# A change to a kernel

A Trainium2 kernel in raw Bass. Each change is traced through the code before it is run; then its result is given, and at the end why.

## The inputs

From the reference program:

~~~python
D_MODEL = 1024
BATCH = 1
SEQ = 1024
DEPTH = 2
N_MIXERS = 2
EPS = 1e-6
A_HEADS = 8
A_HEAD_DIM = D_MODEL // A_HEADS
A_KEY_DIM = A_HEADS * A_HEAD_DIM
A_VAL_DIM = A_HEADS * A_HEAD_DIM
A_QKV_DIM = 2 * A_KEY_DIM + A_VAL_DIM
A_IN_DIM = A_QKV_DIM + A_VAL_DIM + 2 * A_HEADS
CONV_WIDTH = 4
CHUNK = 64
B_HEADS = 8
B_HEAD_DIM = D_MODEL // B_HEADS
B_WIDTH = B_HEADS * B_HEAD_DIM
B_IN_DIM = 4 * B_WIDTH
Q_BLOCK = 128
N_A_LAYERS = (DEPTH + 1) // 2
N_B_LAYERS = DEPTH // 2
kernel_name = 'hybrid_gated_deltanet_stick_breaking'
_drawn_inputs = setup_inputs
def setup_inputs(seed: int = 0) -> dict:
    key = jax.random.key(seed)
    ks = jax.random.split(key, 14)
    f32 = jnp.float32
    x = jax.random.normal(ks[0], (BATCH, SEQ, D_MODEL), f32)
    norm_w = 1.0 + 0.02 * jax.random.normal(ks[1], (DEPTH, D_MODEL), f32)
    a_w_in = jax.random.normal(ks[2], (N_A_LAYERS, D_MODEL, A_IN_DIM), f32) * D_MODEL ** -0.5
    a_conv_w = jax.random.normal(ks[3], (N_A_LAYERS, CONV_WIDTH, A_QKV_DIM), f32) * CONV_WIDTH ** -0.5
    a_a_log = jnp.log(jax.random.uniform(ks[4], (N_A_LAYERS, A_HEADS), f32, 1.0, 16.0))
    dt = jnp.exp(jax.random.uniform(ks[5], (N_A_LAYERS, A_HEADS), f32, np.log(1e-3), np.log(1e-1)))
    a_dt_bias = dt + jnp.log(-jnp.expm1(-dt))
    a_o_norm = 1.0 + 0.02 * jax.random.normal(ks[6], (N_A_LAYERS, A_HEAD_DIM), f32)
    a_w_out = jax.random.normal(ks[7], (N_A_LAYERS, A_VAL_DIM, D_MODEL), f32) * A_VAL_DIM ** -0.5
    b_w_in = jax.random.normal(ks[8], (N_B_LAYERS, D_MODEL, B_IN_DIM), f32) * D_MODEL ** -0.5
    b_w_out = jax.random.normal(ks[9], (N_B_LAYERS, B_WIDTH, D_MODEL), f32) * B_WIDTH ** -0.5
    final_norm_w = 1.0 + 0.02 * jax.random.normal(ks[10], (D_MODEL,), f32)
    return {'x': x, 'norm_w': norm_w, 'a_w_in': a_w_in, 'a_conv_w': a_conv_w, 'a_a_log': a_a_log,
            'a_dt_bias': a_dt_bias, 'a_o_norm': a_o_norm, 'a_w_out': a_w_out,
            'b_w_in': b_w_in, 'b_w_out': b_w_out, 'final_norm_w': final_norm_w}
def setup_inputs(seed=0):
    import zlib
    import numpy as np
    out = dict(_drawn_inputs(seed))
    spreads = {}
    factors = {}
    for name, (base, spread) in spreads.items():
        noise = np.random.default_rng([zlib.crc32(name.encode()), seed]).standard_normal(out[name].shape)
        drawn = base * np.exp(spread * noise) if base else spread * noise
        out[name] = __import__('jax').numpy.asarray(drawn.astype(out[name].dtype))
    for name, factor in factors.items():
        out[name] = (out[name] * factor).astype(out[name].dtype)
    return out
~~~

## The kernel

This version passes the check below. Parts that the changes do not touch are left out, as marked.

~~~python
from contextlib import ExitStack
from math import log
import concourse.bass as bass
from concourse import mybir
ALU = mybir.AluOpType
ACT = mybir.ActivationFunctionType
F32 = mybir.dt.float32
F32R = mybir.dt.float32r
P = 128
D = 1024
T = 1024
KB = D // P
NC = T // P
H = 8
HALF = 512
# ... lines 16 to 35 left out
HOME = 5
# ... lines 37 to 46 left out
    def __init__(self, handle, per, credit=0):
        self.handle, self.per, self.credit = handle, per, credit
    def wait(self, eng, rnd, n):
        eng.wait_ge(self.handle, (rnd + self.credit) * self.per + n)
def build(nc, x, norm_w, a_w_in, a_conv_w, a_a_log, a_dt_bias, a_o_norm, a_w_out,
          b_w_in, b_w_out, final_norm_w, out):
    V, A, G, PE = nc.vector, nc.scalar, nc.gpsimd, nc.tensor
    resid = nc.dram_tensor("resid", (2, KB, P, T), F32).ap()
    o_rows = nc.dram_tensor("o_rows", (EARLY, P, 2, T), F32).ap()
    b_rows = nc.dram_tensor("b_rows", (H - 1, P, 2, T), F32).ap()
# ... lines 57 to 62 left out
    with ExitStack() as ctx:
        def sb(name, shape, dt=F32, stack=ctx):
            return stack.enter_context(nc.sbuf_tensor(name, shape, dt))
        def sem(name):
            return ctx.enter_context(nc.semaphore(name))
        psum = ctx.enter_context(nc.psum_tensor("psum", [P, 8, HALF], F32))
        u_hi = sb("u_hi", [P, KB, T], F32R)
        o_mem = ExitStack()
        o_raw = sb("o_raw", [P, H, T], stack=o_mem)
# ... lines 72 to 81 stand in the diff
        w_hi = sb("w_hi", [P, 2, KB, P], F32R)
        w_lo = sb("w_lo", [P, 2, KB, P], F32R)
# ... lines 84 to 88 left out
        rsb = sb("rsb", [P, T])
        rs_tok = sb("rs_tok", [P, NC])
        NORM_COL, ONORM_COL = 96, 120
        late_mem = ExitStack()
        late = sb("late", [P, KB - HOME, T], stack=late_mem)
        def xT(cb):
            return home[:, cb, :] if cb < HOME else late[:, cb - HOME, :]
        square_mem = ExitStack()
        sq = sb("sq", [P, 2, T], stack=square_mem)
# ... lines 98 to 147 left out
        after = sb("after", [P, P], F32R, delta_mem)
# ... lines 149 to 168 left out
        delta_mem.close()
        late_mem.close()
        attn_mem = ExitStack()
        def sa(name, shape):
            return sb(name, shape, stack=attn_mem)
        soft = sa("soft", [P, 2, T])
        stick = sa("stick", [P, 2, T])
        aT = sa("aT", [P, 2, NC, P])
        b_raw = sa("b_raw", [P, 4, T])
        row_mem = ExitStack()
        o_row = sb("o_row", [P, 2, T], stack=row_mem)
        row_mem.close()
        o_part = sb("o_part", [P, 2, T], F32R, attn_mem)
        w_sum = sa("w_sum", [P, 2, KB // 2, P])
        t_hi = sb("t_hi", [P, 3, KB // 2, HALF], F32R, attn_mem)
        t_mem = ExitStack()
        t_raw = sb("t_raw", [P, 3, KB // 2, HALF], stack=t_mem)
        t_mem.close()
        t_lo = sb("t_lo", [P, 3, KB // 2, HALF], F32R, attn_mem)
        w_raw_b = sa("w_raw_b", [P, 2, KB, P])
# ... lines 189 to 194 stand in the diff
        phase = sem("phase")
        x_in = [sem(f"x_in{i}") for i in range(KB)]
# ... lines 197 to 201 left out
        res_out, late_in = sem("res_out"), sem("late_in")
        o_out, o_back = [sem(f"o_out{i}") for i in range(2)], [sem(f"o_back{i}") for i in range(H - 1)]
        b_out, bo_hi, bo_lo = [sem(f"b_out{i}") for i in range(2)], sem("bo_hi"), sem("bo_lo")
# ... lines 205 to 262 left out
        osum_ready = sig("osum_ready", 2)
        oln_done = sig("oln_done", 2)
# ... lines 265 to 271 stand in the diff
        vt_done = sig("vt_done", 2)
        sc_ready = sig("sc_ready", NC)
        mask_done = sig("mask_done", NC)
        soft_a = sig("soft_a", NC)
# ... lines 276 to 296 left out
        TAIL = [("out", cb) for cb in range(KB)] + [("again", cb) for cb in range(2, KB)]
        SEQ += TAIL
        NUMBER = {key: n for n, key in enumerate(SEQ)}
# ... lines 300 to 312 left out
        def tiles(t, key):
            slot = buffer(key)
# ... lines 315 to 345 left out
        def split_hi(key):
# ... lines 347 to 354 left out
            A.activation(hi_tiles(key), raw_tiles(key), ACT.Copy).then_inc(hi_done, 1)
        def split_lo(key):
            G.wait_ge(hi_done, NUMBER[key] + 1)
            G.tensor_tensor(lo_tiles(key), raw_tiles(key), hi_tiles(key).bitcast(F32),
                            ALU.subtract).then_inc(lo_done, 1)
# ... lines 360 to 403 left out
        GROUP = 3 * KB // 2
        PAIR = 7 * GROUP
# ... lines 406 to 412 left out
        def ring(t, f):
            slot = (f // 2 + NUMBER["last", 0]) % 2
# ... lines 415 to 432 left out
        def factor_hi(f):
# ... lines 434 to 442 left out
            A.activation(ring(w_hi, f), left(f), ACT.Copy).then_inc(s_hi, 1)
        def factor_sums(p):
# ... lines 445 to 450 left out
            G.tensor_tensor(w_sum[:, 1], w_sum[:, 0], raw[:, 0, low], ALU.subtract).then_inc(s_made, 1)
            G.tensor_tensor(raw[:, 1, low], raw[:, 0, low], raw[:, 1, low], ALU.subtract).then_inc(s_made, 1)
        def factor_lo(f):
            G.wait_ge(s_hi, f + 1)
            G.tensor_tensor(ring(w_lo, f), left(f), ring(w_hi, f).bitcast(F32), ALU.subtract).then_inc(s_lo, 1)
            if f >= 4 and ORDER[(f - 4) % 7] == "p2":
                G.wait_ge(s_lo, f + 1)
                G.tensor_tensor(left(f), left(f), w_sum[:, 1], ALU.subtract).then_inc(s_made, 1)
# ... lines 459 to 483 left out
        def pair_products(p, first, last):
            for m in range(first, last):
                g, j, part = m // GROUP, m % GROUP // 3, m % 3
                name, f = ORDER[g], first_of(p) + g
                if j == 0 and part == 0:
                    PE.wait_ge(s_lo, f + 1)
                    if name in ("p2", "p5"):
                        PE.wait_ge(pair_act, 2 * p + (3 if name == "p2" else 4))
                    elif name in ("p7", "p4", "p3"):
                        PE.wait_ge(pair_dve, 5 * p - 5 + {"p7": 1, "p4": 2, "p3": 3}[name])
                    elif p > 1:
                        PE.wait_ge(pair_dve, 5 * p - 5 - (1 if name == "p1" else 0))
                    else:
                        PE.wait_ge(pair_act, 3 if name == "p1" else 4)
                if p == 1 and part == 0:
                    if (name, j) in LO_DVE:
                        PE.wait_ge(ub_lo_dve, LO_DVE.index((name, j)) + 1)
                    else:
                        PE.wait_ge(ub_lo_pool, LO_POOL.index((name, j)) + 1)
                mm = PE.matmul(pair_bank(p, name), ring((w_hi, w_hi, w_lo)[part], f)[:, j],
                               right(*((u_hi, t_hi), (u_lo, t_lo), (u_hi, t_hi))[part], name, j),
                               start=name in STARTS and j == 0 and part == 0, stop=j == KB // 2 - 1 and part == 2,
                               skip_group_check=name not in STARTS)
                if j == KB // 2 - 1 and part == 2:
                    mm.then_inc(pair_ready, 1)
# ... lines 509 to 517 left out
        def tail_group(key):
            PE.wait_ge(lo_done, NUMBER["out", key[1]] + 1)
            PE.wait_ge(proj_taken, FIRST["out", 0] + (1, 3)[key[1] - 2] if key in TAIL[2:4] else FIRST[key] - 1)
            tail_products(key, FIRST[key], half_range(int(key[0] == "again")), range(KB)).then_inc(proj_ready, 1)
        SECOND_BANKS = (3, 5)
# ... lines 523 to 525 left out
        def second_block(half, first, last):
            if first == 0 and last > 0:
                PE.wait_ge(lo_done, NUMBER["out", 1] + 1)
            for k in range(first, last):
                for part in range(3):
                    mm = PE.matmul(psum[:, SECOND_BANKS[half]], (w_hi, w_hi, w_lo)[part][:, buffer(("out", 1)), k],
                                   (u_hi, u_lo, u_hi)[part][:, k, half_range(half)],
                                   start=k == 0 and part == 0, stop=k == KB - 1 and part == 2)
            if first < last == KB:
# ... lines 535 to 540 stand in the diff
        for t in range(H - 2):
            FILLS[t] = ([("z", t)] + [(part, t + 2) for part in "qkv"], 0, in_all(SLOT_FILL))
# ... lines 543 to 550 left out
        def fill(t, s, skip=0, stop=None):
            blocks, first, last = fill_range(t, s)
            if stop is not None:
                last = min(last, first + stop)
            first = min(last, first + skip)
            for key in blocks:
                size = 6 * heads_of(key)
                lo, hi = max(first, 0), min(last, size)
                if lo < hi:
                    products(key, lo, hi)
                first, last = first - size, last - size
        def ended(t, s):
            blocks, first, last = fill_range(t, s)
            ends = []
            for key in blocks:
# ... lines 566 to 569 left out
                first, last = first - size, last - size
# ... lines 571 to 581 left out
        def half_range(half):
            return slice(half * HALF, (half + 1) * HALF)
        STEP_AT = [sum(sum(STEP_FILL, ())[:n]) for n in range(2 * NC + 1)]
        class Fill:
            def __init__(self, run, unit):
                self.run, self.unit, self.done = run, unit, 0
            def to(self, products_before):
# ... lines 589 to 591 left out
        Q_BLOCKS = list(range(NC - 1, -1, -1))
# ... lines 593 to 599 left out
        def banks(n):
            return psum[:, n:n + 2, :].rearrange("p a b -> p (a b)")
# ... lines 602 to 611 left out
        def _(sp):
# ... lines 613 to 629 left out
            for k in range(HOME, KB):
                sp.dma_start(resid[0, k], xT(k)).then_inc(res_out, 16)
            load_w(sp, ("k", 0), of_a(("k", 0)))
            sp.wait_ge(res_out, 16 * (KB - HOME))
# ... lines 634 to 639 left out
            def store_o(t, half):
                sp.wait_ge(oa_lo, 2 * t + half + 1)
                sp.dma_start(o_rows[t, :, :, half_range(half)], o_part_a[:, :, :].bitcast(F32)).then_inc(o_out[half], 16)
# ... lines 643 to 667 left out
            for k in range(HOME, KB):
                sp.dma_start(xT(k), resid[0, k]).then_inc(late_in, 16)
            for cb in range(HOME + 1, KB):
                load_next(("early", cb))
            for i in range(2):
                load_w(sp, ("last", i), wao_v[:, EARLY:H, i * HALF:(i + 1) * HALF])
            def load_pair(p):
# ... lines 675 to 681 left out
                for i, col in enumerate(((0, D), (3 * D, 2 * D))[p % 2]):
                    sp.dma_start(raw_of(p)[:, i], wb_v[:, :, col + h * P:col + (h + 1) * P]).then_inc(pair_in[p % 2], 16)
            def store_b(h, part_no):
                half = 1 - part_no
                sp.wait_ge(bo_lo, 2 * h + part_no + 1)
                sp.dma_start(b_rows[h][:, :, half_range(half)], o_part[:, :, half_range(half)].bitcast(F32)).then_inc(b_out[half], 16)
            def load_b(k):
                for half in range(2):
                    sp.wait_ge(b_out[half], 16 * (k + 1))
                for i, part in enumerate((u_lo, u_hi)):
                    sp.dma_start(part[:, k, :].bitcast(F32), b_rows[k][:, i]).then_inc(o_back[k], 16)
            load_pair(0)
            load_pair(1)
            for k in range(KB):
                sp.wait_ge(proj_taken, LAST_GROUP + KB + k + 1)
                sp.dma_start(resid[1, k], xT(k)).then_inc(res_out, 16)
            load_pair(2)
            load_pair(3)
            for h in range(H - 1):
                for part_no in range(2):
                    if h < H - 2:
                        load_pair(2 * h + 4 + part_no)
# ... lines 704 to 719 left out
            sc_ready.wait(sp, H - 1, NC)
# ... lines 721 to 736 left out
        def _(pool):
# ... lines 738 to 790 left out
            def decay_sums(h, n):
# ... lines 792 to 794 left out
                G.tensor_tensor(sumT[:, n], upto[:, :].unsqueeze(1).broadcast_to((P, NC, P)),
                                g_parts[:, n].bitcast(F32)[:, h, :].unsqueeze(2).broadcast_to((P, NC, P)),
                                ALU.mult).then_inc(sum_in.handle, 1)
# ... lines 798 to 848 left out
            def input_lo(name, first=0, last=HALF_KB):
                for j in range(first, last):
                    pool.wait_ge(ub_hi, HI_ORDER.index((name, j)) + 1)
                    src = b12[:, j] if name == "p4" else right(o_raw, t_raw, name, j)
                    G.tensor_tensor(right(u_lo, t_lo, name, j), src, right(u_hi, t_hi, name, j).bitcast(F32),
                                    ALU.subtract).then_inc(ub_lo_pool, 1)
# ... lines 855 to 871 left out
            def scale_gate(h):
# ... lines 873 to 877 left out
                G.tensor_tensor(b_raw[:, 2], b_raw[:, 2], rsb[:, :], ALU.mult).then_inc(gn_done.handle, 1)
# ... lines 879 to 893 left out
        def _(act):
# ... lines 895 to 899 left out
            def input_hi(name, j):
                dst, src, scale = right(u_hi, t_hi, name, j), right(o_raw, t_raw, name, j), 1.0
# ... lines 902 to 915 left out
                A.activation(dst, src, ACT.Copy, scale=scale).then_inc(ub_hi, 1)
# ... lines 917 to 924 left out
            def b_square_late(cb):
# ... lines 926 to 929 left out
                A.activation(late_square(cb), xT(cb)[:, half_range(1)], ACT.Square).then_inc(b_sq, 1)
            def u_upper(cb):
                act.wait_ge(xt_ready, cb + 1)
                A.activation(u_hi[:, cb, :], turned(cb), ACT.Copy, scale=cols[:, NORM_COL + cb:NORM_COL + cb + 1]
                             ).then_inc(u_hi_done, 1)
            def inverse_rms(rnd):
                act.wait_ge(nsum_ready, rnd + 1)
                A.activation(rsb[:, :], banks(2), ACT.Ln, bias=eps_d[:, 0:1], scale=1.0 / D).then_inc(nln_done, 1)
                act.wait_ge(nln_done, rnd + 1)
                A.activation(rsb[:, :], rsb[:, :], ACT.Exp, scale=-0.5).then_inc(nrs_done, 1)
            def output_upper(h, part_no):
                t = half_range(1 - part_no)
                bo_done.wait(act, h, part_no + 1)
                A.activation(o_part[:, 1, t], o_row[:, 0, t], ACT.Copy).then_inc(bo_hi, 1)
            def take(key, half, dst):
                act.wait_ge(proj_ready, FIRST[key] + half + 1)
                A.activation(dst, psum[:, half], ACT.Copy).then_inc(proj_taken, 1)
            A.preload_act_table_set(LN_EXP)
            act.wait_ge(cols_done, 1)
            for cb in range(KB):
                u_upper(cb)
                square(0, cb)
                if cb in ACT_HOME:
                    A.activation(xT(cb), turned(cb), ACT.Copy).then_inc(xt_act, 1)
# ... lines 954 to 958 left out
            for half in range(2):
                take("gate", half, gate_T[:, half_range(half)])
# ... lines 961 to 969 left out
            A.activation(gtmp[:, 2], gtmp[:, 1], ACT.Abs).then_inc(gate_act, 1)
# ... lines 971 to 975 left out
            A.activation(g_parts[:, 0], graw[:, :, :], ACT.Copy).then_inc(graw_hi, 1)
# ... lines 977 to 982 left out
            def square_kq(h, n):
# ... lines 984 to 992 left out
                A.activation(sq_hi[:, n], sq_kq[n], ACT.Copy).then_inc(sq_hi_done.handle, 1)
                if turn_of(h, n) == 1:
                    A.preload_act_table_set(LN_EXP)
            def silu_conv(h, s):
                convs.wait(act, h, 4 * s + 4)
                A.activation(conv[:, s], conv[:, s], ACT.Silu).then_inc(silu_kq.handle, 1)
            def silu_vz(t):
                if t + 1 < H:
                    convs.wait(act, t + 1, 12)
                    A.activation(conv[:, 2], conv[:, 2], ACT.Silu).then_inc(silu_v.handle, 1)
                if t >= 0:
# ... lines 1004 to 1006 left out
                    A.activation(z_s[:, :], raw[:, 1 if t < H - 1 else 0, 3:], ACT.Silu).then_inc(silu_z.handle, 1)
# ... lines 1008 to 1025 left out
            def stored_hi(t, half):
# ... lines 1027 to 1031 left out
                A.activation(o_part_a[:, 0], o_gated[:, :], ACT.Copy).then_inc(oa_hi, 1)
            def recur(t, s):
                n = s // 3
                if s % 3 == 1:
                    vn_ready.wait(act, t, n + 1)
                    A.activation(v_new[:, :], psum[:, 2, P:2 * P], ACT.Copy).then_inc(vn_done.handle, 1)
# ... lines 1038 to 1043 left out
            def prepare(h, s):
# ... lines 1045 to 1055 left out
                if s == 2:
                    for n, (dst, bk) in enumerate(((flat(decT[:, c]), 6), (eg, 4))):
                        args_ready.wait(act, h, n + 1)
                        A.activation(dst, banks(bk), ACT.Exp).then_inc(dec_ready.handle, 1)
# ... lines 1060 to 1065 left out
                for l in range(1, LEVELS):
                    if s == LEVEL_AT[l] - 1:
                        if l < LEVELS - 1:
                            for g in range(2):
# ... lines 1070 to 1073 left out
                                A.activation(packed(inv_first[:, g], l), columns(half_of(invT[:, h % 2], g), l, 0),
                                             ACT.Copy).then_inc(inv_ev[g].handle, 1)
                        for g in range(2):
                            inv_mm[g].wait(act, h, 3 * l - 2)
                            if l < LEVELS - 1:
                                A.activation(inv[0:SIDE, g], psum[0:SIDE, 4 + 2 * g].rearrange("p (i c) -> p i c", i=4),
                                             ACT.Copy).then_inc(inv_ev[g].handle, 1)
# ... lines 1081 to 1142 left out
            def take_plain(g):
                act.wait_ge(pair_ready, g + 1)
                A.activation(b_raw[:, g % 2, half_range(g // 2)], psum[:, g % 2], ACT.Copy).then_inc(pair_act, 1)
            def take_pair(p, name):
                first = 0 if p % 2 == 0 else 2
                n, dst = (1, b_raw[:, first + 1]) if name == "p1" else (2, b_raw[:, first])
                act.wait_ge(pair_ready, place(p, name) + 1)
                if p >= 2:
                    if p % 2 == 0:
                        bqk_done.wait(act, p // 2 - 1, 4)
                    elif n == 1:
                        vt_ready.wait(act, p // 2 - 1, 2)
                    else:
                        bg_done.wait(act, p // 2 - 1, 1)
                A.activation(dst[:, half_range(0)], pair_bank(p, name), ACT.Copy).then_inc(pair_act, 1)
# ... lines 1158 to 1182 left out
            factor_hi(7)
            for j in range(HALF_KB):
# ... lines 1185 to 1198 stand in the diff
                A.activation(soft[:, slot, 0:w], soft[:, slot, 0:w], ACT.Exp, scale=-1.0).then_inc(soft_b.handle, 1)
                soft_b.wait(act, h, s + 1)
                A.activation(soft[:, slot, 0:w], soft[:, slot, 0:w], ACT.Ln, bias=1.0).then_inc(soft_c.handle, 1)
            def last_upper(part_no):
                t = half_range(1 - part_no)
                bo_done.wait(act, H - 1, part_no + 1)
                A.activation(u_hi[:, H - 1, t], o_raw[:, H - 1, t], ACT.Copy).then_inc(u_hi_done, 1)
            def attend(h, follow):
                fill = Fill(None if not follow else lambda e: ended_pair(14 * h + 11 + e), GROUP)
                for s in range(NC):
                    if follow and s < NC - 1 or not follow and s != 1:
# ... lines 1210 to 1212 left out
                    fill.to(STEP_AT[2 * s])
                    if not follow and s == 0:
                        output_upper(h - 1, 1)
                        split_hi(("out", 0))
                        weights(h, 1)
                    if s + 2 < NC:
# ... lines 1219 to 1231 stand in the diff
                    if s == 5 and follow:
                        output_upper(h, 0)
                    if s == 6 and not follow:
                        last_upper(0)
                        split_hi(("out", 2))
# ... lines 1237 to 1242 stand in the diff
            softplus(0, 1)
            for h in range(H - 1):
# ... lines 1245 to 1249 left out
            def inverse_rms_of_tokens(n):
# ... lines 1251 to 1253 left out
                A.activation(sq[:, 0], banks(FIN_BANKS[n]), ACT.Square,
# ... lines 1255 to 1265 left out
        def _(dve):
# ... lines 1267 to 1271 left out
            def input_lo(name, j):
                dst, hi = right(u_lo, t_lo, name, j), right(u_hi, t_hi, name, j).bitcast(F32)
                dve.wait_ge(ub_hi, HI_ORDER.index((name, j)) + 1)
                if name in ("p6", "b12"):
                    V.tensor_tensor(dst, b12[:, j] if name == "b12" else right(o_raw, t_raw, name, j), hi, ALU.subtract).then_inc(ub_lo_dve, 1)
# ... lines 1277 to 1288 left out
            def sums_t(j):
# ... lines 1290 to 1294 left out
                V.scalar_tensor_tensor(out=t3, in0=xT(HALF_KB + j)[:, half_range(1)],
                                       scalar=cols[:, high_col:high_col + 1], in1=b12[:, j],
                                       op0=ALU.mult, op1=ALU.subtract).then_inc(t_made, 1)
                dve.wait_ge(t_made, n + 1)
                V.scalar_tensor_tensor(out=t2, in0=xT(j)[:, half_range(0)], scalar=cols[:, low_col:low_col + 1],
                                       in1=t3, op0=ALU.mult, op1=ALU.add).then_inc(t_made, 1)
                dve.wait_ge(t_made, n + 2)
                V.scalar_tensor_tensor(out=t4, in0=xT(HALF_KB + j)[:, half_range(0)],
                                       scalar=cols[:, high_col:high_col + 1], in1=t2,
                                       op0=ALU.mult, op1=ALU.subtract).then_inc(t_made, 1)
            def take_pair(p, name):
                first = 0 if p % 2 == 0 else 2
                one, two = b_raw[:, first], b_raw[:, first + 1]
                before, after_half = half_range(0), half_range(1)
                dst, so_far = {"p6": (one[:, after_half], two[:, before]), "p7": (two[:, after_half], two[:, before]),
                               "p5": (two[:, after_half], two[:, after_half]), "p4": (two[:, before], two[:, before]),
                               "p3": (one[:, after_half], one[:, after_half])}[name]
                if name == "p6":
                    dve.wait_ge(pair_act, 2 * p + 3)
                    if p >= 2 and p % 2 == 1:
                        bg_done.wait(dve, p // 2 - 1, 1)
                        vt_ready.wait(dve, p // 2 - 1, 2)
                    elif p >= 2:
                        bqk_done.wait(dve, p // 2 - 1, 4)
# ... lines 1319 to 1321 left out
                V.tensor_tensor(dst, so_far, pair_bank(p, name), ALU.add).then_inc(pair_dve, 1)
            def ended_pair(f):
                p, name = (f - 4) // 7 + 1, ORDER[(f - 4) % 7]
                if name in BY_DVE:
                    take_pair(p, name)
            def output_lower(h, part_no):
                t = half_range(1 - part_no)
                dve.wait_ge(bo_hi, 2 * h + part_no + 1)
                V.tensor_tensor(o_part[:, 0, t], o_row[:, 0, t], o_part[:, 1, t].bitcast(F32), ALU.subtract
                                ).then_inc(bo_lo, 1)
            def rms_by_tokens(rnd):
                dve.wait_ge(rst_ready, rnd + 1)
                V.tensor_copy(rs_tok[:, :], psum[:, 5, 0:NC]).then_inc(rst_done, 1)
            V.memset(rows[:, :], 0.0).then_inc(consts_d, 1)
# ... lines 1336 to 1370 left out
            V.scalar_tensor_tensor(out=graw[:, :, :], in0=by_head(gtmp[:, 3]), scalar=-1.0,
                                   in1=row_a[:, 2, :].unsqueeze(2).broadcast_to((P, H, NC)),
                                   op0=ALU.mult, op1=ALU.mult).then_inc(gate_dve, 1)
# ... lines 1374 to 1377 left out
            def conv_tap(h, tap_no):
# ... lines 1379 to 1381 left out
                if w == 0:
# ... lines 1383 to 1389 left out
                    V.tensor_scalar(conv[:, s], tap, by, None, ALU.mult).then_inc(convs.handle, 1)
                else:
                    convs.wait(dve, h, tap_no)
                    V.scalar_tensor_tensor(out=conv[:, s], in0=tap, scalar=by, in1=conv[:, s],
                                           op0=ALU.mult, op1=ALU.add).then_inc(convs.handle, 1)
            def take_a(key, half):
                part, h = key
                slot = 0 if part in "qv" or key == ("z", H - 1) else 1
# ... lines 1398 to 1411 left out
                V.tensor_tensor(raw[:, slot, 3 + half * HALF:3 + (half + 1) * HALF], psum[:, half],
                                rsb[:, half_range(half)], ALU.mult).then_inc(proj_taken, 1)
# ... lines 1414 to 1417 left out
            V.scalar_tensor_tensor(out=gates[:, :, 1, :],
                                   in0=gtmp[:, 0].rearrange("p n h -> p (n h)").rearrange("p (h n) -> p h n", h=H),
                                   scalar=-1.0, in1=gates[:, :, 0, :],
                                   op0=ALU.mult, op1=ALU.mult).then_inc(gate_dve, 1)
# ... lines 1422 to 1442 left out
            def norm_o(t, half):
# ... lines 1444 to 1448 left out
                dst = o_gated[:, :]
# ... lines 1450 to 1452 left out
                else:
                    dve.wait_ge(proj_ready, FIRST["z", H - 1] + 2)
                    dst = o_raw[:, t, half_range(half)]
# ... lines 1456 to 1526 left out
            def prepare(h, s):
# ... lines 1528 to 1535 left out
                if s == 5:
                    dec_ready.wait(dve, h, 2)
                    V.tensor_tensor(flat(qT[:, c]), flat(qT[:, c]), eg, ALU.mult).then_inc(qg_done.handle, 1)
# ... lines 1539 to 1544 left out
                if s == 12:
                    small_done.wait(dve, h, SMALL - 1)
                    for g in range(2):
                        V.tensor_tensor(half_of(invT[:, c], g).rearrange("p n (b r) -> p n b r", b=BLOCKS),
                                        small_T[:, 4 * g:4 * g + 4, :].unsqueeze(2).broadcast_to((P, 4, BLOCKS, SMALL)),
                                        own_block[:, :].unsqueeze(1).unsqueeze(3).broadcast_to((P, 4, BLOCKS, SMALL)),
                                        ALU.mult).then_inc(t0_done[g].handle, 1)
# ... lines 1552 to 1614 left out
            V.tensor_scalar(minus_col[:, :], cols[:, NORM_COL + KB:NORM_COL + KB + HALF_KB], -1.0, None, ALU.mult
                            ).then_inc(col_done, 1)
            for i in range(2, 2 * KB):
                add_output(i % KB, LAST_GROUP + i, 16 * (KB - HOME))
# ... lines 1619 to 1626 left out
            for j in range(HALF_KB):
                sums_t(j)
# ... lines 1629 to 1641 stand in the diff
                                rs_tok[:, 4 * half:4 * half + 4].unsqueeze(2).broadcast_to((P, 4, P)),
# ... lines 1643 to 1655 stand in the diff
                w, slot = (Q_BLOCKS[s] + 1) * P, s % 2
                sp_done.wait(dve, h, s + 1)
                V.tensor_tensor_scan(stick[:, slot, 0:w][:, ::-1], soft[:, slot, 0:w][:, ::-1],
# ... lines 1659 to 1667 stand in the diff
                    return
                i, n = GROUPS.index((s, g)), group_size(s, g)
                at_ready.wait(dve, h, i + 1)
                V.tensor_copy(aT[:, s % 2, 4 * g:4 * g + n], bank(6, n)).then_inc(at_done.handle, 1)
            def gate_out(h, part_no):
                half = 1 - part_no
                t = slice(half * HALF, (half + 1) * HALF)
                dst = o_row[:, 0, t] if h < H - 1 else o_raw[:, h, t]
                if 1 <= h < H - 1:
                    dve.wait_ge(b_out[half], 16 * h)
                av_ready.wait(dve, h, (4, 8)[part_no])
                bg_done.wait(dve, h, 1)
                V.tensor_tensor(dst, psum[:, 7], b_g[:, t], ALU.mult).then_inc(bo_done.handle, 1)
            def last_lower(part_no):
                t = half_range(1 - part_no)
                dve.wait_ge(u_hi_done, KB + part_no + 1)
                V.tensor_tensor(u_lo[:, H - 1, t], o_raw[:, H - 1, t], u_hi[:, H - 1, t].bitcast(F32),
                                ALU.subtract).then_inc(u_lo_done, 1)
            def attend(h, follow):
                fill = Fill(None if not follow else lambda e: ended_pair(14 * h + 11 + e), GROUP)
                if not follow:
# ... lines 1689 to 1693 left out
                if not follow:
# ... lines 1695 to 1716 left out
                for s in range(NC):
                    ahead = (h, s + 1) if s + 1 < NC else (h + 1, 0)
# ... lines 1719 to 1735 stand in the diff
                        copy_aT(h, s, 0)
                    exponent(*ahead)
                    fill.to(STEP_AT[2 * s + 1])
# ... lines 1739 to 1745 left out
                    if s == 6:
                        output_lower(h, 0)
# ... lines 1748 to 1758 stand in the diff
            rms_by_tokens(1)
            softplus_sum(0, 0)
# ... lines 1761 to 1772 left out
            def add_block(key, half):
# ... lines 1774 to 1778 left out
                bk = SECOND_BANKS[half] if key == TAIL[1] else half if key == TAIL[0] else tail_bank(g)
                V.tensor_tensor(xT(cb)[:, half_range(half)], psum[:, bk],
                                xT(cb)[:, half_range(half)], ALU.add).then_inc(proj_taken, 1)
            def normalise(n):
# ... lines 1783 to 1787 left out
                V.scalar_tensor_tensor(out=fin_o[:, n % 4], in0=banks(FIN_BANKS[n]), scalar=fin_s[:, n, 1:2],
                                       in1=fin_w[:, :], op0=ALU.mult, op1=ALU.mult).then_inc(fin_done, 1)
# ... lines 1790 to 1805 left out
        def _(pe):
# ... lines 1807 to 1859 left out
            for i, m in enumerate((upto, after, ones)):
                dst = psum[:, 4, 64 * i:64 * i + 64]
# ... lines 1862 to 2020 left out
            def late_squares(first, last):
                for cb in range(first, last):
                    pe.wait_ge(b_sq, KB + cb + 1)
                    PE.matmul(psum[:, 3], ones[:, :], late_square(cb), start=cb == 0, stop=cb == KB - 1).then_inc(b_sum, 1)
                if last == KB:
                    PE.matmul(psum[:, 2], ones[:, :], acc[:, half_range(0)], start=True, stop=True).then_inc(nsum_ready, 1)
# ... lines 2027 to 2031 left out
            pair_products(1, 0, 2 * GROUP)
            def project(h, first, last):
                for p in range(2):
                    lo, hi = max(first - PAIR * p, 0), min(last - PAIR * p, PAIR)
# ... lines 2036 to 2046 stand in the diff
                    return
                i, n = GROUPS.index((s, g)), group_size(s, g)
# ... lines 2049 to 2052 left out
                for blk in range(4 * g, 4 * g + n):
                    mm = PE.transpose(psum[:, 6, blk % 4 * P:(blk % 4 + 1) * P],
                                      stick[:, s % 2, blk * P:(blk + 1) * P], ident[:, :])
                mm.then_inc(at_ready.handle, 1)
            def weigh(h, s):
                qb = Q_BLOCKS[s]
                t = slice(qb % 4 * P, (qb % 4 + 1) * P)
# ... lines 2060 to 2080 left out
            def attend(h, follow):
                fill = Fill(None if not follow else lambda m: project(h + 1, m, m + 1), 1)
                for s in range(NC):
# ... lines 2084 to 2087 left out
                    elif follow:
                        if s + 2 == NC:
                            bqk_done.wait(pe, h + 1, 4)
                        arg_done.wait(pe, h, s + 1)
                        scores(h + 1, s + 2 - NC)
                    if s == 0:
                        fill.to(FIRST_FILL)
# ... lines 2095 to 2098 left out
                    if not follow:
# ... lines 2100 to 2103 left out
                    fill.to(middle)
                    if s == 0:
                        transpose_v(h, 1)
                    transpose_a(h, s, 1)
# ... lines 2108 to 2116 stand in the diff
            scores(0, 1)
            pair_products(1, 6 * GROUP, PAIR)
# ... lines 2119 to 2167 left out
~~~

## The check

Each version is built for the chip and then run in the instruction-level simulator with its race detector on. The run must end, and the outputs must be finite and agree with the reference within bounds. A version can fail by a data race, a semaphore race, a deadlock, NaN or inf, wrong values, a read of memory that it has not written, or a refusal by the build. The simulator fills memory that was never written with NaN and refuses most reads of bytes that still belong to an earlier tile.

## Change 1, to the kernel above

~~~diff
--- before.py
+++ after.py
@@ -72,10 +72,11 @@
         o_mem.close()
         u_lo = sb("u_lo", [P, KB, T], F32R)
         qkvg_mem = ExitStack()
-        b_q = sb("b_q", [P, T], stack=qkvg_mem)
-        b_k = sb("b_k", [P, T], stack=qkvg_mem)
+        q_hi = sb("q_hi", [P, T], F32R, qkvg_mem)
+        q_lo = sb("q_lo", [P, T], F32R, qkvg_mem)
         b_v = sb("b_v", [P, NC, P], stack=qkvg_mem)
-        b_g = sb("b_g", [P, T], stack=qkvg_mem)
+        k_hi = sb("k_hi", [P, T], F32R, qkvg_mem)
+        k_lo = sb("k_lo", [P, T], F32R, qkvg_mem)
         qkvg_mem.close()
         home = sb("home", [P, HOME, T])
         w_raw = sb("w_raw", [P, 2, KB, P])
@@ -189,6 +190,7 @@
         causal = sa("causal", [P, P])
         minus_col = sa("minus_col", [P, KB // 2])
         b12 = o_row[:, :, :].rearrange("p a (c t) -> p (a c) t", t=HALF)
+        b_g = o_row[:, 1, :]
         attn_mem.close()
         def sig(name, per, credit=0):
             return Signal(sem(name), per, credit)
@@ -265,7 +267,7 @@
         ors_ready = sig("ors_ready", 2)
         on_done = sig("on_done", 2)
         og_done = sig("og_done", 2)
-        bqk_done = sig("bqk_done", 4)
+        qk_scaled, qk_hi, bqk_done = sig("qk_scaled", 2), sig("qk_hi", 4), sig("bqk_done", 4)
         gn_done = sig("gn_done", 1)
         bg_done = sig("bg_done", 1)
         vt_ready = sig("vt_ready", 2)
@@ -535,6 +537,11 @@
                 mm.then_inc(proj_ready, 1)
         QUARTERS = [slice(HALF + i * 2 * P, HALF + (i + 1) * 2 * P) for i in range(2)]
         FIN_BEHIND = {TAIL[9 + n]: n for n in range(4)}
+        def scored(s):
+            qb = Q_BLOCKS[s]
+            start = P if qb == 4 else 0
+            return banks(2 + 2 * (s % 2))[:, start:start + (qb + 1) * P]
+        QK_PARTS = (slice(P, T), slice(0, P))
         def in_all(fill):
             return [sum(fill[:s + 1]) for s in range(len(fill))]
         FILLS = {-1: ([(part, 1) for part in "qkv"], 0, in_all(FILL_FIRST))}
@@ -1185,14 +1192,23 @@
                 input_hi("p4", j)
             for f in range(4, 6):
                 ended_pair(f)
+            def qk_upper(h, i):
+                part = QK_PARTS[i]
+                qk_scaled.wait(act, h, 2)
+                if h == 0:
+                    act.wait_ge(res_out, 16 * (KB - HOME + KB))
+                else:
+                    sc_ready.wait(act, h - 1, NC - 1 + i)
+                A.activation(k_hi[:, part], b_raw[:, 1, part], ACT.Copy).then_inc(qk_hi.handle, 1)
+                A.activation(q_hi[:, part], b_raw[:, 0, part], ACT.Copy).then_inc(qk_hi.handle, 1)
             def weights(h, s):
                 w, slot = (Q_BLOCKS[s] + 1) * P, s % 2
                 arg_done.wait(act, h, s + 1)
                 A.activation(stick[:, slot, 0:w], stick[:, slot, 0:w], ACT.Exp).then_inc(a_done.handle, 1)
             def softplus(h, s, last_weights=False):
-                w, slot, bk = (Q_BLOCKS[s] + 1) * P, s % 2, 2 + 2 * (s % 2)
+                w, slot = (Q_BLOCKS[s] + 1) * P, s % 2
                 mask_done.wait(act, h, s + 1)
-                A.activation(soft[:, slot, 0:w], banks(bk)[:, 0:w], ACT.Abs).then_inc(soft_a.handle, 1)
+                A.activation(soft[:, slot, 0:w], scored(s), ACT.Abs).then_inc(soft_a.handle, 1)
                 if last_weights:
                     weights(h - 1, NC - 1)
                 soft_a.wait(act, h, s + 1)
@@ -1219,13 +1235,15 @@
                         softplus(h, s + 2)
                     elif follow:
                         softplus(h + 1, s + 2 - NC, s == NC - 2)
+                    if s in (4, 5) and follow:
+                        qk_upper(h + 1, s - 4)
                     if not follow and s == 0:
                         split_hi(("out", 1))
                     fill.to(STEP_AT[2 * s + 1])
                     if s == 1:
                         gn_done.wait(act, h, 1)
                         bo_done.wait(act, h - 1, 2)
-                        A.activation(b_g[:, :], b_raw[:, 2], ACT.Silu).then_inc(bg_done.handle, 1)
+                        A.activation(b_g, b_raw[:, 2], ACT.Silu).then_inc(bg_done.handle, 1)
                         A.preload_act_table_set(LN_EXP)
                     if s == 0 and follow and h > 0:
                         output_upper(h - 1, 1)
@@ -1237,6 +1255,8 @@
                     if s == NC - 1 and not follow:
                         split_hi(("out", 3))
                 fill.to(2 * PAIR - GROUP)
+            for i in range(2):
+                qk_upper(0, i)
             softplus(0, 0)
             for f in range(6, 10):
                 ended_pair(f)
@@ -1629,13 +1649,19 @@
                 if j > 0:
                     input_lo("p6", j - 1)
             input_lo("p6", HALF_KB - 1)
-            def scale_qk(h, part):
+            def scale_qk(h):
                 dve.wait_ge(pair_act, 4 * h + 4)
                 if h > 0:
                     dve.wait_ge(pair_dve, 10 * h)
-                V.scalar_tensor_tensor(out=b_q[:, part], in0=b_raw[:, 0, part], scalar=float(P) ** -0.5,
-                                       in1=rsb[:, part], op0=ALU.mult, op1=ALU.mult).then_inc(bqk_done.handle, 1)
-                V.tensor_tensor(b_k[:, part], b_raw[:, 1, part], rsb[:, part], ALU.mult).then_inc(bqk_done.handle, 1)
+                V.tensor_tensor(b_raw[:, 1], b_raw[:, 1], rsb[:, :], ALU.mult).then_inc(qk_scaled.handle, 1)
+                V.scalar_tensor_tensor(out=b_raw[:, 0], in0=b_raw[:, 0], scalar=float(P) ** -0.5,
+                                       in1=rsb[:, :], op0=ALU.mult, op1=ALU.mult).then_inc(qk_scaled.handle, 1)
+            def qk_lower(h, i):
+                part = QK_PARTS[i]
+                for n, (lo, hi) in enumerate(((k_lo, k_hi), (q_lo, q_hi))):
+                    qk_hi.wait(dve, h, 2 * i + n + 1)
+                    V.tensor_tensor(lo[:, part], b_raw[:, 1 - n, part], hi[:, part].bitcast(F32), ALU.subtract
+                                    ).then_inc(bqk_done.handle, 1)
             def scale_v(h, half):
                 vt_ready.wait(dve, h, half + 1)
                 V.tensor_tensor(half_of(b_v, half), bank(7),
@@ -1643,13 +1669,13 @@
                                 ALU.mult).then_inc(vt_done.handle, 1)
             def mask(h, s):
                 qb = Q_BLOCKS[s]
-                diag = banks(2 + 2 * (s % 2))[:, qb * P:(qb + 1) * P]
+                diag = scored(s)[:, qb * P:(qb + 1) * P]
                 sc_ready.wait(dve, h, s + 1)
                 V.tensor_tensor(diag, diag, causal[:, :], ALU.min).then_inc(mask_done.handle, 1)
             def softplus_sum(h, s):
-                w, slot, bk = (Q_BLOCKS[s] + 1) * P, s % 2, 2 + 2 * (s % 2)
+                w, slot = (Q_BLOCKS[s] + 1) * P, s % 2
                 soft_c.wait(dve, h, s + 1)
-                V.scalar_tensor_tensor(out=soft[:, slot, 0:w], in0=banks(bk)[:, 0:w], scalar=0.0,
+                V.scalar_tensor_tensor(out=soft[:, slot, 0:w], in0=scored(s), scalar=0.0,
                                        in1=soft[:, slot, 0:w], op0=ALU.max, op1=ALU.add
                                        ).then_inc(sp_done.handle, 1)
             def scan(h, s):
@@ -1659,9 +1685,9 @@
                                      soft[:, slot, 0:w][:, ::-1], 0.0, ALU.add, ALU.bypass
                                      ).then_inc(scan_done.handle, 1)
             def exponent(h, s):
-                w, slot, bk = (Q_BLOCKS[s] + 1) * P, s % 2, 2 + 2 * (s % 2)
+                w, slot = (Q_BLOCKS[s] + 1) * P, s % 2
                 scan_done.wait(dve, h, s + 1)
-                V.tensor_tensor(stick[:, slot, 0:w], banks(bk)[:, 0:w], stick[:, slot, 0:w],
+                V.tensor_tensor(stick[:, slot, 0:w], scored(s), stick[:, slot, 0:w],
                                 ALU.subtract).then_inc(arg_done.handle, 1)
             def copy_aT(h, s, g):
                 if (s, g) not in GROUPS:
@@ -1719,17 +1745,19 @@
                     fill.to(STEP_AT[2 * s])
                     softplus_sum(*ahead)
                     if s == 5:
-                        scale_qk(h + 1, slice(P, T))
+                        qk_lower(h + 1, 0)
                     if s + 2 < NC:
                         mask(h, s + 2)
-                        if s == 5:
-                            scale_qk(h + 1, slice(0, P))
+                    if s == 4:
+                        scale_qk(h + 1)
                     else:
                         mask(h + 1, s + 2 - NC)
                     if s == NC - 1:
                         fill.to(STEP_AT[2 * s + 1] - GROUP)
                         copy_aT(h, s, 0)
                     scan(*ahead)
+                    if s == 5:
+                        qk_lower(h + 1, 1)
                     if s == 0:
                         scale_v(h, 0)
                     if s < NC - 1:
@@ -1748,11 +1776,11 @@
                 gate_out(h, 1)
                 fill.to(2 * PAIR - GROUP)
             dve.sem_inc(bo_done.handle, 2)
-            dve.wait_ge(res_out, 16 * (KB - HOME + KB))
             dve.wait_ge(nrs_done, 2)
-            for part in (slice(0, 2 * P), slice(2 * P, T)):
-                scale_qk(0, part)
+            scale_qk(0)
             ended_pair(5)
+            for i in range(2):
+                qk_lower(0, i)
             dve.wait_ge(consts, CONSTS_A + 2)
             mask(0, 0)
             ended_pair(7)
@@ -2036,11 +2064,14 @@
                     if lo < hi:
                         pair_products(2 * h + p, lo, hi)
             def scores(h, s):
-                w, bk, qb = (Q_BLOCKS[s] + 1) * P, 2 + 2 * (s % 2), Q_BLOCKS[s]
-                for c in range(0, w, HALF):
-                    n = min(HALF, w - c)
-                    mm = PE.matmul(psum[:, bk + c // HALF, 0:n], b_q[:, qb * P:(qb + 1) * P],
-                                   b_k[:, c:c + n], start=True, stop=True)
+                qb, to = Q_BLOCKS[s], scored(s)
+                queries, w = slice(qb * P, (qb + 1) * P), (qb + 1) * P
+                first = HALF - P if qb == 4 else HALF
+                for keys in (slice(0, min(first, w)), slice(first, w)):
+                    if keys.start < w:
+                        for part in range(3):
+                            mm = PE.matmul(to[:, keys], (q_hi, q_hi, q_lo)[part][:, queries], (k_hi, k_lo, k_hi)[part][:, keys],
+                                           start=part == 0, stop=part == 2)
                 mm.then_inc(sc_ready.handle, 1)
             def transpose_a(h, s, g):
                 if (s, g) not in GROUPS:
@@ -2108,9 +2139,10 @@
                     if s == NC - 1:
                         weigh(h, s)
                     fill.to(step_end)
+            pair_products(1, 2 * GROUP, 3 * GROUP)
             bqk_done.wait(pe, 0, 4)
             scores(0, 0)
-            pair_products(1, 2 * GROUP, 4 * GROUP)
+            pair_products(1, 3 * GROUP, 4 * GROUP)
             rms_to_tokens(1)
             pair_products(1, 4 * GROUP, 6 * GROUP)
             pe.wait_ge(rst_done, 2)
~~~

### Trace

**Step 1. Hunks in order.**
- SBUF: `b_q`, `b_k`, `b_g` go. `q_hi`, `q_lo`, `k_hi`, `k_lo` come in under `qkvg_mem`, which closes before `home`.
- `b_g = o_row[:, 1, :]` becomes a view.
- Semaphores: `qk_scaled` (2 per head) and `qk_hi` (4) are new; `bqk_done` stays at 4.
- `scored(s)` gives the score view in banks 2-3 or 4-5, shifted by 128 columns for `qb == 4`. `QK_PARTS` is new.
- ACT: `qk_upper`, `softplus` through `scored`, calls at s 4 and 5, `b_g` writes into the view, and two initial `qk_upper` calls.
- DVE: `scale_qk` works in place in `b_raw`. `qk_lower` is new. `mask`, `softplus_sum` and `exponent` use `scored`. The per-step order in `attend` is edited. The start-up is edited.
- PE: `scores` issues three products per key range; `pair_products` at the start are re-split.

**Step 2. Space and the new operands.**
The five tiles of `qkvg_mem` take 5 x 4 KiB = 20 KiB, and `home` is `[P, 5, T]`, also 20 KiB, at the same place. So the peak does not grow. `k_lo` now lies on `home[:, 4]`. Are the residual rows stored before it is overwritten? For h = 0, `act.wait_ge(res_out, 16 * (KB - HOME + KB))` = 176 stands in `qk_upper`, which covers the three early and eight late stores. `qk_lower` waits on `qk_hi`, so it inherits that order. That closes.

**Step 3. `scored` bounds.**
For `qb = 7` the view is columns 0:1024 and the key ranges are 0:512 and 512:1024, one bank each. For `qb = 4` (s = 3) it is columns 128:768 of banks 4-5. The first range is keys 0:384, at columns 128:512, in bank 4. The second is 384:640, at columns 512:768, in bank 5. No product crosses a bank. For `qb = 3`, w = 512, and the second range starts at 512, which is not below w. Each range opens with `start=part == 0`, one group per bank at a time, so the `has_written` clearing harms nothing.

**Step 4. `scale_qk` and the splits.**
`scale_qk` writes `b_raw[:, 1]`, then `b_raw[:, 0]`, with 2 increments of `qk_scaled`. `qk_upper` waits for 2 and makes two `qk_hi` increments per part. `qk_lower` waits for `2 * i + n + 1`, that is 1, 2, 3, 4, in the order k, q, k, q that ACT writes. `bqk_done` reaches 4 per head. For h > 0 the overwriting of keys 128:1024 waits `sc_ready` for 7 scores of head h-1. The last block, `qb = 0`, uses only columns 0:128, and that part waits for all 8. The counts agree.

**Step 5. The DVE step loop.**
The new text reads:
`if s + 2 < NC:` / `mask(h, s + 2)` / `if s == 4:` / `scale_qk(h + 1)` / `else:` / `mask(h + 1, s + 2 - NC)`.
Which `if` owns the `else`? The `if s == 4:` stands at the indentation of the `else`, directly before it, so the `else` belongs to `s == 4`. Before the change it belonged to `s + 2 < NC`. Trips with h = 0:
- s = 0: `mask(0, 2)`, then also `mask(1, -6)`.
- s = 1: `mask(0, 3)`, then `mask(1, -5)`.
- s = 3: `mask(0, 5)`, then `mask(1, -3)`.
- s = 4: `mask(0, 6)`, then `scale_qk(1)`.
- s = 5: `mask(0, 7)`, then `mask(1, -1)`.
- s = 6 and 7: only `mask(1, 0)` and `mask(1, 1)`.

**Step 6. What `mask(1, -6)` does.**
`Q_BLOCKS[-6]` of the eight-entry list is `Q_BLOCKS[2]` = 5, and `-6 % 2` is 0 in Python, so `diag` is the same region as for `mask(0, 2)`: banks 2-3, columns 640:768. Could it block? With r the credit-adjusted round, its wait is `sc_ready >= (r+1)*8 - 5`, which equals `r*8 + 3`, the very value `mask(0, 2)` has waited for. So nothing hangs. A second `min` with `causal` leaves the values unchanged if the first has landed. But the second instruction reads in place what the first writes, back to back on the Vector engine, with no wait between them on `mask_done`. The Trainium skill's VectorE page says that the DRAIN does not make a same-engine read-after-write safe and that a semaphore is needed. This is one unordered pair.

**Step 7. The counter.**
Each extra call also executes `.then_inc(mask_done.handle, 1)`. Relative to the head's base, masks 0 and 1 give 2, `mask(0, 2)` gives 3, and `mask(1, -6)` gives 4. `softplus(0, 3)` waits for `mask_done` 4 and then reads `scored(3)` in banks 4-5. Value 4 is now reached before `mask(0, 3)` has run, and without its `sc_ready >= 4` guard. So ACT can read the scores while PE writes bank 4 or while DVE changes the diagonal. The printed ACT lines add no other wait for that mask or score. After s = 1 the count is 6, and it stays ahead: head 0 brings five surplus increments, and every later head adds five more if it runs this loop. Every later `mask_done` wait is loose. Surplus increments cannot cause a deadlock where, as here, every wait is a `wait_ge`.

**Step 8. `b_g` in `o_row[:, 1]`.**
`o_row` closes before `o_part` is allocated, and both are `[P, 2, T]` of 4-byte elements, so `o_part[:, 1]` is now also `b_g`. Within a head, `output_upper` for half t follows `bo_done`, by which time `gate_out` has read that half of `b_g`. That closes. Across heads, ACT at s = 0 writes `o_part[:, 1, 0:512]` for head h-1. At s = 1 it writes all of `b_g` for head h after `gn_done.wait(act, h, 1)` and `bo_done.wait(act, h - 1, 2)`. Does either cover `store_b(h - 1, 1)`, whose DMA reads `o_part[:, :, 0:512]`? `bo_done` is incremented by `gate_out`, before the DMA is even issued. `gn_done` comes from `scale_gate`, whose waits are left out. The printed `b_out` waits are in SP's `load_b` and in `gate_out`, the latter only later in the head. On the printed lines the ACT write and the DMA read have no order, a second race.

**Step 9. Start-up.**
`b12` is also in `o_row`. DVE's own `b12` readers precede `scale_qk(0)`, and `qk_upper(0, i)` on ACT waits for its `qk_scaled` increments before the first `b_g` write. Some Pool readers' waits lie in unseen lines. `pair_products(1, 2 * GROUP, 3 * GROUP)` then `3 * GROUP, 4 * GROUP` covers the former range without gap or overlap.

**Step 10. Weighing.**
The wrongly bound `else` acts in the first trip of `attend(0, ...)` and on every schedule: an in-place DVE pair without a wait, then ACT reads released one or more masks early. The aliased `b_g` follows from head 1 on. Wrong values are possible too, but the race detector should meet the unordered accesses first. The surplus increments all come from DVE in program order, so a semaphore race is the less likely label. The forecast is a data race.

Verdict before the run: it fails with a data race (chance of passing: 3 in 100).

### Result

The version failed with a data race.

~~~text
RaceCondition: Single-core race (core 0)
READ(psum) without proper synchronization with prior op WRITE(psum) which is DVE instruction #1053, but this READ is only synchronized with DVE instructions through #1050.
Prior Instruction I-5950 : DVE TensorTensor wait:S[sc_ready]>=3 out=[dt.float32@psum_set+1664:[[4096, 128], [1, 128]]] in=[dt.float32@psum_set+1664:[[4096, 128], [1, 128]], dt.float32@causal_set:[[128, 128], [1, 128]]] op=AluOpType.min  update:S[mask_done]++1
Current Instruction I-5952 : DVE TensorTensor wait:S[sc_ready]>=3 out=[dt.float32@psum_set+1664:[[4096, 128], [1, 128]]] in=[dt.float32@psum_set+1664:[[4096, 128], [1, 128]], dt.float32@causal_set:[[128, 128], [1, 128]]] op=AluOpType.min  update:S[mask_done]++1
~~~

## Trying a fix

Steps 5 and 6 found it: I-5950 is `mask(0, 2)`, I-5952 is `mask(1, -6)`, both on columns 640:768 (`psum_set+1664`) behind `sc_ready` >= 3. The `else:` must return to `s + 2 < NC`. Step 8's unordered `b_g` write needs both `b_out` counts.

~~~diff
--- before.py
+++ after.py
@@ -1244,4 +1244,7 @@
                         gn_done.wait(act, h, 1)
                         bo_done.wait(act, h - 1, 2)
+                        if h > 0:
+                            for half in range(2):
+                                act.wait_ge(b_out[half], 16 * h)
                         A.activation(b_g, b_raw[:, 2], ACT.Silu).then_inc(bg_done.handle, 1)
                         A.preload_act_table_set(LN_EXP)
@@ -1749,6 +1752,6 @@
                     if s + 2 < NC:
                         mask(h, s + 2)
-                    if s == 4:
-                        scale_qk(h + 1)
+                        if s == 4:
+                            scale_qk(h + 1)
                     else:
                         mask(h + 1, s + 2 - NC)
~~~

Each score block gets one `mask` again, so `mask_done` rises by 8 per head. Both stores of head h - 1 end before `b_g` is rewritten; their last input, `output_upper(h - 1, 1)`, precedes the new wait on ACT. The risk is a deadlock: the matching `output_lower` stands in a left-out line, likely at s = 1, and `scale_qk` at s = 4 needs the whole q/k pair under a left-out `STEP_FILL`. A pass is somewhat more likely than not. Chance of passing: 69 in 100.

The patched version passed the check.

With the `else:` under `s + 2 < NC` again, `mask(1, -6)` is no longer issued, so the reported pair does not arise, and the run bears this out; the patched version was not run on a chip. That hunk cures the fault. The `b_out` waits were not tested alone, and whether `b_g` "needs" them is a guess at the left-out waits of `scale_gate`. They may be surplus. "Their last input, `output_upper(h - 1, 1)`" is false: `output_lower` writes `o_part[:, 0, t]` after it.

## Why change 1 failed

A count such as `mask_done` names a score block only while each block brings exactly one increment, in the order in which the waits count them. Before the change the two calls of `mask` were the exclusive arms of `s + 2 < NC`, so each step made one call, on a new block, behind its own `sc_ready` count.

On a chip the reported pair is harmless in value, since `min` with `causal` twice gives the same result. Its surplus `mask_done` increment is not: `softplus(0, 3)` waits for 4, which is reached before `mask(0, 3)` and its `sc_ready` wait, so ACT can read unwritten or unmasked scores (not run).

The trace in hindsight. The forecast of a data race was right, by the real cause. Steps 5 and 6 decided it, and they hold.

The result confirms the pair of step 6. Step 7's early `softplus` was not run by itself. Its "every later head adds five more" rests on left-out guards for the last head.

Step 8's race between `b_g` and the `o_part` DMA read rests partly on the left-out waits of `scale_gate`. The failing run stopped before head 1, and the patched version has the `b_out` waits, so no run shows whether that race was there. Step 9 left some Pool waits open; the patched version passed with those lines as they were.

To carry over. When a change puts a new `if` in front of an existing `else`, recheck which condition owns the `else` and run the loop by hand. Negative Python indices can turn a wrong branch into a valid repeat of an earlier instruction, with surplus semaphore increments.
